# A change to a kernel

A Trainium2 kernel in raw Bass. Each change is traced through the code before it is run; then its result is given, and at the end why.

## The inputs

From the reference program:

~~~python
D_MODEL = 1024
BATCH = 1
SEQ = 1024
DEPTH = 1
CHUNK = 64
HEAD_DIM = 64
N_HEADS_A = 8
N_KV_A = 2
GROUP_A = N_HEADS_A // N_KV_A
N_HEADS_B = 8
WIDTH_A = N_HEADS_A * HEAD_DIM
KV_WIDTH_A = N_KV_A * HEAD_DIM
WIDTH_B = N_HEADS_B * HEAD_DIM
MIX_WIDTH = WIDTH_A + WIDTH_B
WINDOW = 128
WIN_CHUNKS = WINDOW // CHUNK
BAND = WIN_CHUNKS * CHUNK
NUM_BUCKETS = 32
MAX_DISTANCE = 128
Q_BLOCK = 128
EPS = 1e-6
NEG_INF = -1e30
IN_SIZES = (WIDTH_A, KV_WIDTH_A, KV_WIDTH_A, WIDTH_A, WIDTH_B, WIDTH_B, WIDTH_B, WIDTH_B, N_HEADS_B)
IN_WIDTH = sum(IN_SIZES)
SPLITS = tuple(int(v) for v in np.cumsum(IN_SIZES)[:-1])
kernel_name = "hymba_swa_sinks_fox_gated_hybrid"
_drawn_inputs = setup_inputs
def setup_inputs(seed: int = 0) -> dict:
    key = jax.random.key(seed)
    ks = jax.random.split(key, 12)
    f32 = jnp.float32
    x = jax.random.normal(ks[0], (BATCH, SEQ, D_MODEL), f32)
    norm_gain = 1.0 + 0.05 * jax.random.normal(ks[1], (DEPTH, D_MODEL), f32)
    w_in = jax.random.normal(ks[2], (DEPTH, D_MODEL, IN_WIDTH), f32) * D_MODEL ** -0.5
    b_forget = 1.0 + 0.1 * jax.random.normal(ks[3], (DEPTH, N_HEADS_B), f32)
    q_norm_a = 1.0 + 0.05 * jax.random.normal(ks[4], (DEPTH, HEAD_DIM), f32)
    k_norm_a = 1.0 + 0.05 * jax.random.normal(ks[5], (DEPTH, HEAD_DIM), f32)
    q_norm_b = 1.0 + 0.05 * jax.random.normal(ks[6], (DEPTH, HEAD_DIM), f32)
    k_norm_b = 1.0 + 0.05 * jax.random.normal(ks[7], (DEPTH, HEAD_DIM), f32)
    sinks = 0.5 * jax.random.normal(ks[8], (DEPTH, N_HEADS_A), f32)
    rel_bias_table = 0.5 * jax.random.normal(ks[9], (NUM_BUCKETS, N_HEADS_A), f32)
    w_out = jax.random.normal(ks[10], (DEPTH, MIX_WIDTH, D_MODEL), f32) * MIX_WIDTH ** -0.5
    return {"x": x, "norm_gain": norm_gain, "w_in": w_in, "b_forget": b_forget,
            "q_norm_a": q_norm_a, "k_norm_a": k_norm_a, "q_norm_b": q_norm_b, "k_norm_b": k_norm_b,
            "sinks": sinks, "rel_bias_table": rel_bias_table, "w_out": w_out}
def setup_inputs(seed=0):
    import zlib
    import numpy as np
    out = dict(_drawn_inputs(seed))
    spreads = {}
    factors = {'b_forget': 4.281,
     'q_norm_a': 8.0,
     'k_norm_a': 8.0,
     'q_norm_b': 6.853,
     'k_norm_b': 7.403,
     'sinks': 8.0,
     'rel_bias_table': 2.797}
    for name, (base, spread) in spreads.items():
        noise = np.random.default_rng([zlib.crc32(name.encode()), seed]).standard_normal(out[name].shape)
        drawn = base * np.exp(spread * noise) if base else spread * noise
        out[name] = __import__('jax').numpy.asarray(drawn.astype(out[name].dtype))
    for name, factor in factors.items():
        out[name] = (out[name] * factor).astype(out[name].dtype)
    return out
~~~

## The kernel

This version passes the check below. Parts that the changes do not touch are left out, as marked.

~~~python
from contextlib import ExitStack
import numpy as np
import concourse.bass as bass
from concourse import mybir
F32 = mybir.dt.float32
F32R = mybir.dt.float32r
BF16 = mybir.dt.bfloat16
ALU = mybir.AluOpType
ACT = mybir.ActivationFunctionType
AX = mybir.AxisListType
P = 128
SEQ = 1024
DM = 1024
HD = 64
NH = 8
WID = NH * HD
NT = SEQ // P
NK = DM // P
NP = NH // 2
PAIR = 2 * HD
CHUNK = 64
KEYS_A = 192
BUCKETS = 32
TOEP = 320
EPS = 1e-6
BIG = 1e30
KV = 2 * 2 * HD
QA, KA, GA, QB, KB, VB, GB, FB = 0, 512, 768, 1280, 1792, 2304, 2816, 3328
CHUNKS = [QA, QB, KB, VB, GA, GB]
BANKS = 4
TILE_B = [7, 1, 5, 3, 6, 0, 4, 2]
TILES_A = NP * NT
SCORES_A = 2 * TILES_A
TURNS_A = TILES_A // 2
BATCHES_A = TILES_A // 4
LAG = 2
def hybrid_layer(nc, x, norm_gain, w_in, b_forget, q_norm_a, k_norm_a, q_norm_b, k_norm_b,
                 sinks, rel_table, w_out, one_hot, toep_dram, c_dram, out):
    with ExitStack() as ctx:
        at = [16512]
        def place(name, shape, dt, offset=None):
            size = int(np.prod(shape[1:])) * (2 if dt == BF16 else 4)
            o = at[0] if offset is None else offset
            if offset is None:
                at[0] += (size + 31) // 32 * 32
            return nc.alloc_sbuf_tensor_at(name, shape, dt, offset=o)
        def region(size):
            o = at[0]
            at[0] += size
            return o
        def sem(name):
            return ctx.enter_context(nc.semaphore(name))
# ... lines 53 to 83 left out
        v_diag = place("v_diag", [P, 2 * NT, 2, PAIR], F32, r_vb)
        prob_a = place("prob_a", [P, 4, 3 * PAIR], F32, r_raw)
        pT_a = place("pT_a", [P, 4, 3 * PAIR], F32, r_raw + 6144)
        hT_spare = place("hT_spare", [P, NT, 2, 512], F32, r_hhi)
        q_raw = hT_spare[:, 0:2, 1, :]
# ... lines 89 to 96 left out
        k_raw = [k_raw0[:, :, :], hT_spare[:, 6:8, 1, :]]
        c_keys = place("c_keys", [P, 2, SEQ], F32, r_raw + 8192)
        prob_big = place("prob_big", [P, 2, SEQ], F32, r_work)
        prob_small = place("prob_small", [P, 2, SEQ // 2], F32, r_work + 8192)
# ... lines 101 to 103 left out
        wo_raw = place("wo_raw", [P, DM], F32, r_vabias)
        yT_hi = place("yT_hi", [P, 2, NK, P], F32R, r_raw)
        yT_lo = place("yT_lo", [P, 2, NK, P], F32R, r_raw + 8192)
        x_res = place("x_res", [P, 2, DM], F32, r_qk + 32768)
        o_sb = place("o_sb", [P, 2, DM], F32, r_qk + 32768 + 8192)
        ident = place("ident", [P, P], F32)
        flip = place("flip", [P, P], F32, r_vb + 2048)
        ident_h = place("ident_h", [P, P], BF16)
        mask_h = place("mask_h", [P, P], BF16)
        hot = place("hot", [BUCKETS, TOEP], F32, r_vb)
        bf = place("bf", [P, NH], F32, r_vb + 3072)
        table = place("table", [BUCKETS, NH], F32, r_vb + 3584)
        small = place("small", [P, 176], F32)
        cols = [0]
        def columns(n):
            cols[0] += n
            return small[:, cols[0] - n:cols[0]]
        f_tok = columns(NT * NH).rearrange("p (t h) -> p t h", t=NT)
        g_raw, g_sc = columns(4), columns(4)
        sink = columns(NH)
        eps_t = columns(1)
        x_ss, x_rt, x_rs = columns(NT), columns(NT), columns(NT)
        ss, rt, rs = (columns(2 * NH).rearrange("p (t h) -> p t h", t=2) for _ in range(3))
        mx, den, rd, es = (small[:, 16 * i:16 * i + 16] for i in range(4))
        dt_ = columns(16)
        ps = nc.alloc_psum_tensor("ps", [P, 8, 512], F32)
        def bank_a(u):
            return 6 if u == 1 else 2 * (u % 2)
        def head_probs(u, h):
            c0 = 0 if u % NT else 1
            return prob_a[:, u % 4, :].rearrange("p (c w k) -> p c w k", c=3, w=2)[:, c0:3, h, :]
        def y_bank(t, b):
            return 2 if (t, b) == (0, 0) else 4 + 2 * (t % 2) + b
        def y_count(t, b):
            return {(1, 0): 2, (0, 1): 3}.get((t, b), 2 * t + b + 1)
        def prob_b(u):
            n = (TILE_B[u % 8] + 1) * P
            return (prob_big if u % 2 == 0 else prob_small)[:, (u // 2) % 2, 0:n]
        def scores_b(u):
            b = 0 if u % 2 == 0 else 2 + (u // 2) % 2
            return ps[:, b:b + 2 - u % 2, :].rearrange("p b s -> p (b s)")
        def slot_b(u):
            return 8 * ((u // 8) % 2) + TILE_B[u % 8]
        def is_last(p):
            return isinstance(p, int) and p == NP
        s_x = [sem(f"x_in{i}") for i in range(4)]
        s_gain = sem("gain_in")
        s_w = [sem("w_half0_in"), sem("w_half1_in")]
        s_small, s_bf = sem("small_in"), sem("forget_bias_in")
        s_hot = sem("hot_in")
        s_toepw, s_toepr, s_cw = sem("toep_out"), sem("toep_in"), sem("c_out")
        s_ck, s_wo = sem("c_keys_in"), sem("wo_in")
        s_xr = [sem("x_res_in0"), sem("x_res_in1")]
        s_o = [sem("out_stored0"), sem("out_stored1")]
        s_cst, s_zero = sem("constants_set"), sem("consts_base")
        s_xsq, s_xrt, s_xrs, s_xn = sem("x_squared"), sem("x_root"), sem("x_rstd"), sem("x_normed")
        s_xT, s_hhi, s_hlo = sem("x_turned"), sem("hT_hi_set"), sem("hT_lo_set")
        s_whi, s_wlo, s_wused = sem("w_hi_set"), sem("w_lo_set"), sem("w_slice_used")
        s_proj, s_evac = sem("projected"), sem("projection_read")
        s_sq, s_ss, s_rt, s_rs = sem("squared"), sem("squares_summed"), sem("root_set"), sem("rstd_set")
        s_T, s_Te = sem("qk_turned"), sem("qk_stored")
        s_gsc = sem("gains_scaled")
        s_f, s_fT, s_fa, s_fd = sem("f_tok_set"), sem("f_turned"), sem("f_act"), sem("f_dve")
        s_tb, s_tbe, s_fl, s_fle, s_bias = (sem("toep_row_made"), sem("toep_row_set"), sem("bias_flipped"),
# ... lines 168 to 171 left out
        s_khi, s_klo, s_qhi, s_qlo = sem("k_hi_set"), sem("k_lo_set"), sem("q_hi_set"), sem("q_lo_set")
        s_S, s_L, s_E = sem("scores_made"), sem("scores_biased"), sem("exponentials_set")
        s_PT0, s_PT1 = sem("probs_turned0"), sem("probs_turned1")
        s_pa, s_pd = sem("probs_T_by_act"), sem("probs_T_by_dve")
        s_O, s_y = sem("pv_made"), sem("y_written")
        s_ee, s_dt, s_rd = sem("sink_exp"), sem("denominator_set"), sem("denominator_inverted")
# ... lines 178 to 182 left out
        def f32(ap):
            return ap.bitcast(F32)
        def chunk_cols(n):
            return CHUNKS[n - 1]
        @block.sync
        def _(sp):
            def load_x(t):
                if t >= 4:
                    sp.wait_ge(s_xT, 2 * (t - 4) + 2)
                sp.dma_start(xs[:, t % 4, :], x[t * P:(t + 1) * P, :]).then_inc(s_x[t % 4], 16)
            def load_w(n, half):
                if n >= 1:
                    sp.wait_ge(s_wlo, NK * (n - 1) + 4 * half + 4)
                c = chunk_cols(n)
                sp.dma_start(w_raw[:, 4 * half:4 * half + 4, :],
                             w_in[512 * half:512 * half + 512, c:c + 512].rearrange("(k p) c -> p k c", p=P)
                             ).then_inc(s_w[half], 16)
# ... lines 200 to 227 left out
            def head_rows(r):
                return slice(r * HD, (r + 1) * HD)
            def stage_b(p, r):
                for half in range(2):
                    for dst, which in ((k_raw[r], 2), (q_raw, 1)):
                        src = qkT[head_rows(r), which, bass.ds(p, 1), :].rearrange("p a (c s) -> p (a c) s", c=2)
                        sp.dma_start(dst[head_rows(half), :, :], src).then_inc(s_st[r], 16)
                sp.dma_start(c_keys[:, r:r + 1, :], c_dram[bass.ds(p * 2 + r, 1), :].partition_broadcast(P)
                             ).then_inc(s_st[r], 16)
            def load_wo(k):
                sp.dma_start(wo_raw[:, :], w_out[bass.ds(k * P, P), :]).then_inc(s_wo, 16)
# ... lines 239 to 262 left out
            with sp.Fori(1, NP) as p:
                sp.wait_ge(s_L, p * 16 + 57)
                stage_b(p, 0)
                sp.wait_ge(s_wolo, p * 2 - 1)
                load_wo(p * 2 - 1)
                sp.wait_ge(s_L, p * 16 + 65)
                stage_b(p, 1)
                sp.wait_ge(s_wolo, p * 2)
# ... lines 271 to 308 left out
            def wait_next(semaphore, q, step, known):
                if known is None:
                    pool.wait_ge(semaphore, q)
                    pool.reg_add(q, q, step)
                else:
                    pool.wait_ge(semaphore, known)
            def split_q(r, known=True):
                wait_next(s_st[r], (staged0, staged1)[r], 80, 80 if known else None)
                nc.gpsimd.tensor_copy(q_hl[r], q_raw).then_inc(s_qhi, 1)
                wait_next(s_qhi, q_his, 1, r + 1 if known else None)
                low = q_hl[r][HD:P, :, :]
                nc.gpsimd.tensor_tensor(low, q_raw[HD:P, :, :], f32(low), ALU.subtract).then_inc(s_qlo, 1)
                wait_next(s_qlo, q_los, 1, r + 1 if known else None)
            def split_wo(k):
                hi, lo = (w[:, bass.ds(k, 1), :].rearrange("p a c -> p (a c)") for w in (wo_hi, wo_lo))
                wait_next(s_wo, parts, 16, 16 * (k + 1) if isinstance(k, int) else None)
                nc.gpsimd.tensor_copy(hi, wo_raw[:, :]).then_inc(s_wohi, 1)
                pool.wait_ge(s_wohi, k + 1)
                nc.gpsimd.tensor_tensor(lo, wo_raw[:, :], f32(hi), ALU.subtract).then_inc(s_wolo, 1)
# ... lines 328 to 335 left out
                split_wo(p * 2)
            split_wo(NK - 1)
        @block.scalar
        def _(act):
            def split_hi(n, cols, ks):
                for k in ks:
                    if isinstance(n, int) and n == 0:
                        act.wait_ge(s_w[k // 4], 32)
                    else:
                        act.wait_ge(s_w[k // 4], n * 16 + 32)
                        if k < NK - 1:
                            act.wait_ge(s_wused, n * (NK - 1) + (k - NK + 2))
                        else:
                            act.wait_ge(s_proj, n * NT)
                    nc.scalar.copy(w_hi[:, k, 0:cols], w_raw[:, k, 0:cols]).then_inc(s_whi, 1)
            def square_x(t):
                act.wait_ge(s_x[t % 4], 16 * (t // 4 + 1))
                nc.scalar.activation(x_sq[:, :], xs[:, t % 4, :], ACT.Square,
                                     accum_out=x_ss[:, t:t + 1]).then_inc(s_xsq, 1)
                act.wait_ge(s_xsq, t + 1)
                if t == 0:
                    act.wait_ge(s_gsc, 1)
                nc.scalar.activation(x_rt[:, t:t + 1], x_ss[:, t:t + 1], ACT.Sqrt, scale=1.0 / DM,
                                     bias=eps_t[:, 0:1]).then_inc(s_xrt, 1)
            def hT_high(t):
                for b in range(2):
                    act.wait_ge(s_xT, 2 * t + b + 1)
                    nc.scalar.copy(hT_hi[:, t, 4 * b:4 * b + 4, :],
                                   ps[:, 6 + b, :].rearrange("p (k c) -> p k c", k=4)).then_inc(s_hhi, 1)
            def square(j, t, groups):
                act.wait_ge(s_proj, j + 1)
                if not (isinstance(j, int) and j < 2):
                    act.wait_ge(s_ss, j - 1)
                nc.scalar.activation(sq[:, t % 2, 0:groups * HD], ps[:, t % BANKS, 0:groups * HD],
                                     ACT.Square).then_inc(s_sq, 1)
            def root(j, t, groups):
                act.wait_ge(s_ss, j + 1)
                nc.scalar.activation(rt[:, t % 2, 0:groups], ss[:, t % 2, 0:groups], ACT.Sqrt, scale=1.0 / HD,
                                     bias=eps_t[:, 0:1]).then_inc(s_rt, 1)
            def norm_roots(j, t, groups):
                square(j, t, groups)
                root(j, t, groups)
            def store_ka(j):
                act.wait_ge(s_T, j + 1)
                nc.scalar.activation(kTa[:, :, j * P:(j + 1) * P],
                                     ps[:, 4 + j % 2, 0:2 * P].rearrange("p (g c) -> p g c", g=2),
                                     ACT.Copy, scale=g_sc[:, 3:4]).then_inc(s_Te, 1)
            def store_qk(which, j, t):
                act.wait_ge(s_T, j + 1)
                nc.scalar.activation(qkT[:, bass.ds(which, 1), :, t * P:(t + 1) * P].rearrange("p a b c -> p (a b) c"),
                                     ps[:, 4 + t % 2, :].rearrange("p (g c) -> p g c", g=NP),
                                     ACT.Copy, scale=g_sc[:, bass.ds(which, 1)]).then_inc(s_Te, 1)
            square_x(0)
            split_hi(0, KV + NH, range(4))
            for s in range(NT + 2):
                if s < NT:
                    hT_high(s)
                if s == 0:
                    square_x(1)
                    split_hi(0, KV + NH, range(4, NK))
                if s >= 2:
                    root(s - 2, s - 2, 2)
                if s == LAG + 2:
                    act.wait_ge(s_gsc, 2)
                if s >= LAG + 2:
                    store_ka(s - 2 - LAG)
                if s + 2 < NT:
                    square_x(s + 2)
                if s == NT:
                    split_hi(1, 512, range(NK))
                if 1 <= s <= NT:
                    square(s - 1, s - 1, 2)
            for t in range(NT):
                if t == NT - 1:
                    split_hi(2, 512, [NK - 1])
                norm_roots(NT + t, t, NH)
                if t == NT - 2:
                    split_hi(2, 512, range(NK - 1))
                if t < LAG:
# ... lines 415 to 417 left out
                if t == 3:
                    act.wait_ge(s_fd, 2)
                    nc.scalar.activation(fe[:, :], fe[:, :], ACT.Exp).then_inc(s_fa, 1)
                    act.wait_ge(s_fa, 1)
                    nc.scalar.activation(fe[:, :], fe[:, :], ACT.Ln, bias=1.0).then_inc(s_fa, 1)
            act.wait_ge(s_cw, 16)
            with act.Fori(2, 4) as n:
                for t in range(NT):
                    j = n * NT + t
                    if t == NT - 1:
                        split_hi(n + 1, 512, [NK - 1])
                    norm_roots(j, t, NH)
                    if t == NT - 2:
                        split_hi(n + 1, 512, range(NK - 1))
                    if t < LAG:
                        store_qk(n - 2, j - LAG, NT - LAG + t)
                    else:
                        store_qk(n - 1, j - LAG, t - LAG)
            def exp_scores(p, u, base, pr, slot):
                act.wait_ge(s_L, p * 16 + (base + u + 1))
                nc.scalar.activation(pr, pr, ACT.Exp, scale=-1.0, bias=mx[:, slot:slot + 1],
                                     accum_out=den[:, slot:slot + 1]).then_inc(s_E, 1)
            def store_probs_a(u):
                act.wait_ge(s_PT0, u // 2 + 1)
                if u >= 4:
                    act.wait_ge(s_O, u - 3)
                o = 0 if u % NT else P
                nc.scalar.copy(pT_a[:, u % 4, o:3 * P], ps[:, 4, o:3 * P]).then_inc(s_pa, 1)
            for s in range(TILES_A + 2):
                if s % 2 == 0 and s >= 2:
                    store_probs_a(s - 2)
                if s < TILES_A:
                    for h in range(2):
                        exp_scores(0, 2 * s + h, 0, head_probs(s, h), (2 * s + h) % 16)
                if s < LAG:
                    store_qk(2, 4 * NT - LAG + s, NT - LAG + s)
                if s % 4 == 0 and s >= 4:
                    b = s // 4 - 1
                    for h in range(2):
                        own = slice(8 * (b % 2) + h, 8 * (b % 2) + 8, 2)
                        head = 2 * (b // 2) + h
                        nc.scalar.activation(es[:, own], mx[:, own], ACT.Exp, bias=sink[:, head:head + 1]).then_inc(s_ee, 1)
            def split_high(p, r, half):
                act.wait_ge(s_st[r], p * 80 + 80)
                nc.scalar.copy(k_hi[r][:, half, :], k_raw[r][:, half, :]).then_inc(s_khi, 1)
            split_hi(5, 512, range(NK))
            for t in range(2 * NT):
                if t == NT - 1:
                    split_hi(6, 512, [NK - 1])
                act.wait_ge(s_proj, 5 * NT + t + 1)
                if t >= 2:
                    act.wait_ge(s_evac, 5 * NT + t - 1)
                nc.scalar.activation(ge[:, t % 2, :], ps[:, t % BANKS, :], ACT.Sigmoid).then_inc(s_ge, 1)
                if t == NT + 5:
# ... lines 472 to 475 left out
            def store_probs_b(p, u):
                nb = min(4, TILE_B[u % 8] + 1)
                act.wait_ge(s_PT0, p * 16 + (TURNS_A + u + 1))
                act.wait_ge(s_O, p * 16 + (TILES_A + u - 1))
                nc.scalar.copy(pT_b[:, u % 2, 0:nb, :],
                               ps[:, 4, 0:nb * P].rearrange("p (k c) -> p k c", k=nb)).then_inc(s_pa, 1)
            def attend_b(p, units):
                for u in units:
                    if not (u in (0, 1) and isinstance(p, int)):
                        store_probs_b(p, u - 2)
                    exp_scores(p, u, SCORES_A, prob_b(u), slot_b(u))
                    if u % 8 in (4, 5) and not is_last(p):
                        split_high(p, 0 if u < 0 else 1, u % 2)
            attend_b(0, range(8))
            with act.Fori(1, NP) as p:
                attend_b(p, range(-8, 8))
            attend_b(NP, range(-8, 0))
            def yT_high(t, b):
                act.wait_ge(s_yT, y_count(t, b))
                if t >= 2:
                    act.wait_ge(s_op, 2 * (t - 2) + 2)
                nc.scalar.copy(yT_hi[:, t % 2, 4 * b:4 * b + 4, :],
                               ps[:, y_bank(t, b), :].rearrange("p (k c) -> p k c", k=4)).then_inc(s_yhi, 1)
            yT_high(0, 0)
# ... lines 500 to 508 left out
        def _(dve):
            nc.vector.memset(eps_t[:, :], EPS).then_inc(s_gsc, 1)
            def scale_gains():
                dve.wait_ge(s_small, 80)
                nc.vector.tensor_scalar(g_sc[:, 0:2], g_raw[:, 0:2], -(HD ** -0.5), None, ALU.mult)
                nc.vector.tensor_copy(g_sc[:, 2:4], g_raw[:, 2:4])
                nc.vector.tensor_scalar(bias_a[:, :, KEYS_A], sink[:, :], -1.0, None, ALU.mult).then_inc(s_gsc, 1)
            def split_lo(n, cols, ks):
                for k in ks:
                    dve.wait_ge(s_whi, n * NK + (k + 1))
                    nc.vector.tensor_tensor(w_lo[:, k, 0:cols], w_raw[:, k, 0:cols], f32(w_hi[:, k, 0:cols]),
                                            ALU.subtract).then_inc(s_wlo, 1)
            def norm_x(t):
                dve.wait_ge(s_xrt, t + 1)
                nc.vector.reciprocal(x_rs[:, t:t + 1], x_rt[:, t:t + 1]).then_inc(s_xrs, 1)
                dve.wait_ge(s_xrs, t + 1)
                if t == 0:
                    dve.wait_ge(s_gain, 16)
                nc.vector.scalar_tensor_tensor(out=xs[:, t % 4, :], in0=xs[:, t % 4, :], scalar=x_rs[:, t:t + 1],
                                               in1=gain_row[:, :], op0=ALU.mult, op1=ALU.mult).then_inc(s_xn, 1)
            def hT_low(t):
                for b in range(2):
                    dve.wait_ge(s_hhi, 2 * t + b + 1)
                    nc.vector.tensor_tensor(hT_lo[:, t, 4 * b:4 * b + 4, :],
                                            ps[:, 6 + b, :].rearrange("p (k c) -> p k c", k=4),
                                            f32(hT_hi[:, t, 4 * b:4 * b + 4, :]), ALU.subtract).then_inc(s_hlo, 1)
            def sum_squares(j, t, groups):
                dve.wait_ge(s_sq, j + 1)
                nc.vector.tensor_reduce(ss[:, t % 2, 0:groups],
                                        sq[:, t % 2, 0:groups * HD].rearrange("p (g d) -> p g d", d=HD),
                                        AX.X, ALU.add).then_inc(s_ss, 1)
            def rstd(j, t, groups):
                dve.wait_ge(s_rt, j + 1)
                nc.vector.reciprocal(rs[:, t % 2, 0:groups], rt[:, t % 2, 0:groups]).then_inc(s_rs, 1)
                dve.wait_ge(s_rs, j + 1)
            def scaled(j, t, between=None):
                sum_squares(j, t, NH)
                if between is not None:
                    between()
                rstd(j, t, NH)
                dve.wait_ge(s_T, j - 3)
                nc.vector.tensor_tensor(qn[:, t % 4, :].rearrange("p (g d) -> p g d", d=HD),
                                        ps[:, t % BANKS, :].rearrange("p (g d) -> p g d", d=HD),
                                        rs[:, t % 2, :].unsqueeze(2).to_broadcast([P, NH, HD]),
                                        ALU.mult).then_inc(s_evac, 1)
            def chunk0_tile(j):
                rstd(j, j, 2)
                nc.vector.tensor_copy(v_a[:, j, :], ps[:, j % BANKS, P:2 * P])
                nc.vector.tensor_tensor(f_tok[:, j, :], ps[:, j % BANKS, KV:KV + NH], bf[:, :], ALU.add).then_inc(s_f, 1)
                if j >= 4:
                    dve.wait_ge(s_T, j - 3)
                for twice in range(2):
                    last = nc.vector.tensor_tensor(
                        qn[:, j % 4, 0:256].rearrange("p (g w d) -> p g w d", g=2, w=2)[:, :, twice, :],
                        ps[:, j % BANKS, 0:P].rearrange("p (g d) -> p g d", d=HD),
                        rs[:, j % 2, 0:2].unsqueeze(2).to_broadcast([P, 2, HD]), ALU.mult)
                last.then_inc(s_evac, 1)
            norm_x(0)
            split_lo(0, KV + NH, range(4))
            for s in range(NT + 2):
                if s < NT:
                    hT_low(s)
                if s == 0:
                    norm_x(1)
                    split_lo(0, KV + NH, range(4, NK))
                if s == 2:
                    dve.wait_ge(s_bf, 16)
                if s >= 2:
                    chunk0_tile(s - 2)
                if s + 2 < NT:
                    norm_x(s + 2)
                if s == 3:
                    scale_gains()
                    dve.wait_ge(s_tb, 1)
                    nc.vector.tensor_scalar(toep_row[:, :], ps[0:NH, 5, 0:TOEP], -1.0, None,
                                            ALU.mult).then_inc(s_tbe, 1)
                if s == NT:
                    split_lo(1, 512, range(NK))
                if 1 <= s <= NT:
                    sum_squares(s - 1, s - 1, 2)
            for t in range(NT - 1):
                scaled(NT + t, t)
                if t == NT - 2:
                    split_lo(2, 512, range(NK))
                if t == 1:
                    for half in range(2):
                        dve.wait_ge(s_fT, half + 1)
                        last = nc.vector.tensor_copy(fz[:, half * 512:half * 512 + 512], ps[0:NH, 6 + half, :])
                    last.then_inc(s_fd, 1)
                    dve.wait_ge(s_fd, 1)
                    nc.vector.scalar_tensor_tensor(out=fe[:, :], in0=fz[:, :], scalar=-1.0, in1=fz[:, :],
                                                   op0=ALU.mult, op1=ALU.min).then_inc(s_fd, 1)
                    nc.vector.memset(f_ones[:, :], 1.0)
                if t == 4:
                    dve.wait_ge(s_fa, 2)
                    nc.vector.scalar_tensor_tensor(out=fz[:, :], in0=fz[:, :], scalar=0.0, in1=fe[:, :],
                                                   op0=ALU.min, op1=ALU.subtract).then_inc(s_fd, 1)
                    dve.wait_ge(s_fd, 3)
                    nc.vector.tensor_tensor_scan(c_row[:, :], f_ones[:, :], fz[:, :], 0.0,
                                                 ALU.mult, ALU.add).then_inc(s_fd, 1)
                if t in (4, 5):
                    for i in range(2 * (t - 4), 2 * (t - 4) + 2):
# ... lines 611 to 625 left out
            def next_scores():
                dve.wait_ge(s_S, scored)
                dve.reg_add(scored, scored, 1)
            def head_of(which, p, r):
                return (qkT[:, which, bass.ds(p, 1), :].rearrange("p a s -> p (a s)")
                        .rearrange("p (t c) -> p t c", c=PAIR)[:, :, r * HD:(r + 1) * HD])
            def finish_a(b):
                c = slice(8 * (b % 2), 8 * (b % 2) + 8)
                dve.wait_ge(s_ee, 2 * b + 2)
                nc.vector.tensor_tensor(dt_[:, c], den[:, c], es[:, c], ALU.add).then_inc(s_dt, 1)
                dve.wait_ge(s_dt, b + 1)
                nc.vector.reciprocal(rd[:, c], dt_[:, c]).then_inc(s_rd, 1)
                dve.wait_ge(s_rd, b + 1)
                dve.wait_ge(s_O, 4 * b + 4)
                y = qkT[:, 0, b // 2, 512 * (b % 2):512 * (b % 2) + 512]
                nc.vector.tensor_tensor(y.rearrange("p (c d) -> p c d", d=HD),
                                        ps[:, 6 + b % 2, :].rearrange("p (c d) -> p c d", d=HD),
                                        rd[:, c].unsqueeze(2).to_broadcast([P, 8, HD]), ALU.mult).then_inc(s_y, 1)
            def least_scores_a(u):
                c0 = 0 if u % NT else CHUNK
                for h in range(2):
                    head, slot = 2 * (u // NT) + h, (2 * u + h) % 16
                    scores, bias = (a.rearrange("p (c k) -> p c k", k=CHUNK) for a in (
                        ps[:, bank_a(u) + h, c0:KEYS_A], bias_a[:, head, c0:KEYS_A]))
                    next_scores()
                    nc.vector.tensor_tensor_reduce(
                        head_probs(u, h), scores, bias, 1.0, bias_a[:, head, KEYS_A:KEYS_A + 1],
                        ALU.add, ALU.min, mx[:, slot:slot + 1]).then_inc(s_L, 1)
            for s in range(TILES_A + 3):
                if s % 4 == 3 and s >= 7:
                    finish_a(s // 4 - 1)
                if s == 0:
                    dve.wait_ge(s_wlo, 5 * NK)
                    scaled(4 * NT - 1, NT - 1, lambda: least_scores_a(0))
                elif s < TILES_A:
                    if s >= 4:
                        dve.wait_ge(s_PT0 if s % 2 == 0 else s_PT1, (s - 4) // 2 + 1)
                    least_scores_a(s)
                if s % 2 == 1 and 3 <= s < TILES_A + 2:
                    u = s - 2
                    dve.wait_ge(s_PT1, u // 2 + 1)
                    if u >= 4:
                        dve.wait_ge(s_O, u - 3)
                    nc.vector.tensor_copy(pT_a[:, u % 4, :], ps[:, 5, 0:3 * P]).then_inc(s_pd, 1)
            finish_a(BATCHES_A - 1)
            def split_low(p, r, half):
                dve.wait_ge(s_khi, p * 4 + (2 * r + half + 1))
                nc.vector.tensor_tensor(k_lo[r][:, half, :], k_raw[r][:, half, :], f32(k_hi[r][:, half, :]),
                                        ALU.subtract).then_inc(s_klo, 1)
# ... lines 675 to 701 left out
            def finish_b(p, g):
                pair, r, odd = p if g >= 0 else p - 1, (g // 2) % 2, 1 - g % 2
                def own(tiles):
                    return tiles.rearrange("p (t o) d -> p t o d", o=2)[:, :, odd, :]
                dve.wait_ge(s_O, p * 16 + (TILES_A + 4 * g + 4))
                d, q = (a[:, 8 * r:8 * r + 8].rearrange("p (t o) -> p t o", o=2)[:, :, odd] for a in (den, rd))
# ... lines 708 to 713 left out
                gate = own(gate_b[:, :, bass.ds(pair * PAIR + r * HD, HD)])
                nc.vector.tensor_tensor(y, y, gate, ALU.mult).then_inc(s_y, 1)
            def store_probs_b(p, u):
                nb = TILE_B[u % 8] - 3
                dve.wait_ge(s_PT1, p * 8 + (TURNS_A + u // 2 + 1))
                dve.wait_ge(s_O, p * 16 + (TILES_A + u - 1))
                nc.vector.tensor_copy(pT_b[:, u % 2, 4:4 + nb, :],
                                      ps[:, 5, 0:nb * P].rearrange("p (k c) -> p k c", k=nb)).then_inc(s_pd, 1)
            def attend_b(p, units):
                for u in units:
                    lead = isinstance(p, int) and u >= 0
                    if u % 4 == 3 and not (lead and u < 7):
                        finish_b(p, (u - 7) // 4)
                    r, n = (u // 8) % 2, (TILE_B[u % 8] + 1) * P
                    if not (lead and u < 4):
                        dve.wait_ge(s_PT0, p * 16 + (TURNS_A + u - 3))
                        if u % 2 == 0:
                            dve.wait_ge(s_PT1, p * 8 + (TURNS_A + u // 2 - 1))
                    next_scores()
                    nc.vector.tensor_tensor_reduce(
                        prob_b(u), scores_b(u)[:, 0:n], c_keys[:, r, 0:n], 1.0, 3e38, ALU.add, ALU.min,
                        mx[:, slot_b(u):slot_b(u) + 1]).then_inc(s_L, 1)
                    if u % 2 == 0 and not (lead and u < 2):
                        store_probs_b(p, u - 2)
                    if u % 8 in (5, 6) and not is_last(p):
                        split_low(p, 0 if u < 0 else 1, (u + 1) % 2)
            dve.wait_ge(s_evac, 7 * NT)
            attend_b(0, range(8))
            with dve.Fori(1, NP) as p:
                attend_b(p, range(-8, 8))
            attend_b(NP, range(-8, 0))
            def yT_low(t, b):
                dve.wait_ge(s_yhi, y_count(t, b))
                nc.vector.tensor_tensor(yT_lo[:, t % 2, 4 * b:4 * b + 4, :],
                                        ps[:, y_bank(t, b), :].rearrange("p (k c) -> p k c", k=4),
                                        f32(yT_hi[:, t % 2, 4 * b:4 * b + 4, :]), ALU.subtract).then_inc(s_ylo, 1)
            yT_low(0, 0)
            store_probs_b(NP, -2)
            yT_low(1, 0)
            finish_b(NP, -1)
            yT_low(0, 1)
            for t in range(NT + 1):
# ... lines 756 to 759 left out
                if t >= 1:
# ... lines 761 to 764 left out
                    for b in range(2):
                        dve.wait_ge(s_op, 2 * r + b + 1)
                        nc.vector.tensor_tensor(o_sb[:, r % 2, 512 * b:512 * b + 512], ps[:, 2 * (r % 2) + b, :],
                                                x_res[:, r % 2, 512 * b:512 * b + 512], ALU.add).then_inc(s_osb, 1)
        @block.tensor
        def _(pe):
            def turn(dst, src):
                return nc.tensor.transpose(dst, src, ident[:, :])
            def turn_x(t):
                pe.wait_ge(s_xn, t + 1)
                if t == 0:
                    pe.wait_ge(s_cst, 4)
                for b in range(2):
                    if t >= 1:
                        pe.wait_ge(s_hlo, 2 * (t - 1) + b + 1)
                    for k in range(4):
                        last = turn(ps[:, 6 + b, k * P:(k + 1) * P], xs[:, t % 4, (4 * b + k) * P:(4 * b + k + 1) * P])
                    last.then_inc(s_xT, 1)
            def project(n, t, j, cols, first):
                if not (first and t < BANKS):
                    pe.wait_ge(s_evac, j - BANKS + 1)
                for k in range(NK):
# ... lines 787 to 789 left out
                    for i, (h, w) in enumerate(((hT_hi, w_hi), (hT_hi, w_lo), (hT_lo, w_hi))):
                        mm = nc.tensor.matmul(ps[:, t % BANKS, 0:cols], h[:, t, k, :], w[:, k, 0:cols],
                                              start=(k == 0 and i == 0), stop=(k == NK - 1 and i == 2))
                    if t == NT - 1 and k < NK - 1:
                        mm.then_inc(s_wused, 1)
                mm.then_inc(s_proj, 1)
            def turn_qk(j, t, blocks, early=False):
                pe.wait_ge(s_evac, j + 1)
                if not early:
                    pe.wait_ge(s_Te, j - 1)
                for g in range(blocks):
                    last = turn(ps[:, 4 + t % 2, g * P:(g + 1) * P], qn[:, t % 4, g * P:(g + 1) * P])
                last.then_inc(s_T, 1)
            for s in range(NT + 1):
                if s < NT:
# ... lines 805 to 816 left out
            for t in range(NT):
# ... lines 818 to 823 left out
                if t == 0:
                    pe.wait_ge(s_f, NT)
                    for i in range(NT):
                        last = turn(ps[0:NH, 6 + i // 4, (i % 4) * P:(i % 4 + 1) * P], f_tok[:, i, :])
                        if i % 4 == 3:
                            last.then_inc(s_fT, 1)
                if t in (3, 5):
                    if t == 3:
# ... lines 832 to 839 left out
            with pe.Fori(2, 4) as n:
                for t in range(NT):
                    j = n * NT + t
                    project(n, t, j, 512, False)
                    turn_qk(j - LAG, (t - LAG) % NT, NP)
            def scores_a(u):
                p, t = u // NT, u % NT
                k0, c0 = (t * P - CHUNK, 0) if t else (0, CHUNK)
                if u in (0, 3):
                    pe.wait_ge(s_evac, 3 * NT + 6 if u == 0 else 4 * NT)
                elif u == 1:
                    pe.wait_ge(s_fle, NP)
                else:
                    pe.wait_ge(s_L, 2 * u - 2)
                for h in range(2):
                    rows = slice(h * HD, (h + 1) * HD)
                    nc.tensor.matmul(ps[:, bank_a(u) + h, c0:KEYS_A], qkT[rows, 0, p, t * P:(t + 1) * P],
                                     kTa[rows, p // 2, k0:(t + 1) * P], start=True, stop=True).then_inc(s_S, 1)
            def turn_probs_a(u):
                pe.wait_ge(s_E, 2 * u + 2)
                if u < 2:
                    pe.wait_ge(s_Te, 4 * NT - 1 + u)
                else:
                    pe.wait_ge(s_pa if u % 2 == 0 else s_pd, u // 2)
                for c in range(0 if u % NT else 1, 3):
                    last = turn(ps[:, 4 + u % 2, c * P:(c + 1) * P], prob_a[:, u % 4, c * P:(c + 1) * P])
                last.then_inc(s_PT0 if u % 2 == 0 else s_PT1, 1)
            def weigh_a(u):
                p, t, b = u // NT, u % NT, u // 4
                pe.wait_ge(s_pa if u % 2 == 0 else s_pd, u // 2 + 1)
                if u % 4 == 0 and b >= 2:
                    pe.wait_ge(s_y, b - 1)
                if u == 0:
                    pe.wait_ge(s_vd, 128)
                c0 = 0 if t else 1
                for c in range(c0, 3):
                    last = nc.tensor.matmul(ps[:, 6 + b % 2, (u % 4) * PAIR:(u % 4 + 1) * PAIR],
                                            pT_a[:, u % 4, c * P:(c + 1) * P], v_diag[:, 2 * t - 1 + c, p // 2, :],
                                            start=(c == c0), stop=(c == 2))
                last.then_inc(s_O, 1)
            for s in range(TILES_A + 3):
                if s == 0:
                    scores_a(0)
                if s + 1 < TILES_A:
                    scores_a(s + 1)
                if s < LAG:
                    turn_qk(4 * NT - LAG + s, NT - LAG + s, NP)
                elif s < TILES_A + 2:
                    turn_probs_a(s - 2)
                if s >= 3:
                    weigh_a(s - 3)
            with pe.Fori(4, 7) as n:
                for t in range(NT):
                    project(n, t, n * NT + t, 512, False)
            def scores_b_made(p, u, lead):
                r, i = (u // 8) % 2, TILE_B[u % 8]
                if u % 8 == 0:
                    pe.wait_ge(s_qlo, p * 2 + (u // 8 + 1))
                    pe.wait_ge(s_klo, p * 4 + (2 * (u // 8) + 2))
                if lead and u in (0, 1, 3):
                    pe.wait_ge(s_evac, 7 * NT - 2 + (u + 1) // 2)
                else:
                    pe.wait_ge(s_L, p * 16 + (SCORES_A + u - (1 if u % 2 == 0 else 3)))
                q = q_hl[r][:, i // 4, (i % 4) * P:(i % 4 + 1) * P]
                n, banks = (i + 1) * P, scores_b(u)
                for c in range(0, n, 512):
                    w = min(512, n - c)
                    for k in (k_hi, k_lo):
                        nc.tensor.matmul(banks[:, c:c + w], q, k[r][:, c // 512, 0:w],
                                         start=(k is k_hi), stop=(k is k_lo))
                nc.tensor.matmul(banks[:, i * P:n], ident_h[:, :], mask_h[:, :],
                                 start=False, stop=True, skip_group_check=True).then_inc(s_S, 1)
            def turn_probs_b(p, u):
                nb = TILE_B[u % 8] + 1
                pe.wait_ge(s_E, p * 16 + (SCORES_A + u + 1))
                pe.wait_ge(s_pa, p * 16 + (TURNS_A + u))
                for k in range(min(4, nb)):
                    last = turn(ps[:, 4, k * P:(k + 1) * P], prob_b(u)[:, k * P:(k + 1) * P])
                last.then_inc(s_PT0, 1)
                if nb > 4:
                    pe.wait_ge(s_pd, p * 8 + (TURNS_A + u // 2))
                    for k in range(4, nb):
                        last = turn(ps[:, 5, (k - 4) * P:(k - 3) * P], prob_b(u)[:, k * P:(k + 1) * P])
                    last.then_inc(s_PT1, 1)
            def weigh_b(p, u):
                i = TILE_B[u % 8]
                pe.wait_ge(s_pa, p * 16 + (TURNS_A + u + 1))
                if i > 3:
                    pe.wait_ge(s_pd, p * 8 + (TURNS_A + u // 2 + 1))
                if u % 4 == 0:
                    pe.wait_ge(s_y, p * 4 + (BATCHES_A + u // 4 - 1))
                pair = p if u >= 0 else p - 1
                o = ps[:, 6 + (u // 4) % 2, (i // 2) * PAIR:(i // 2 + 1) * PAIR]
                for k in range(i + 1):
                    last = nc.tensor.matmul(o, pT_b[:, u % 2, k, :], v_b[:, k, bass.ds(pair * PAIR, PAIR)],
                                            start=(k == 0), stop=(k == i))
                last.then_inc(s_O, 1)
            def attend_b(p, units):
                for u in units:
                    lead = isinstance(p, int) and u >= 0
                    scores_b_made(p, u, lead)
                    if not (lead and u < 2):
                        turn_probs_b(p, u - 2)
                    if not (lead and u < 3):
                        weigh_b(p, u - 3)
            attend_b(0, range(8))
            with pe.Fori(1, NP) as p:
                attend_b(p, range(-8, 8))
            attend_b(NP, range(-8, 0))
            def turn_y(t, b):
                if t >= 2:
                    pe.wait_ge(s_ylo, y_count(t - 2, b))
                for k in range(4):
                    last = turn(ps[:, y_bank(t, b), k * P:(k + 1) * P], qkT[:, b, k, t * P:(t + 1) * P])
                last.then_inc(s_yT, 1)
            def out_product(t, b, part):
                for k in range(4 * part, 4 * part + 4):
                    if t == 0 and b == 0:
                        pe.wait_ge(s_wolo, k + 1)
                    for i, (y, w) in enumerate(((yT_hi, wo_hi), (yT_hi, wo_lo), (yT_lo, wo_hi))):
                        mm = nc.tensor.matmul(ps[:, 2 * (t % 2) + b, :], y[:, t % 2, k, :],
                                              w[:, k, 512 * b:512 * b + 512],
                                              start=(k == 0 and i == 0), stop=(k == NK - 1 and i == 2))
                return mm
            pe.wait_ge(s_L, SCORES_A + 16 * NP - 2)
            turn_y(0, 0)
            turn_probs_b(NP, -2)
# ... lines 967 to 991 left out
def bucket_one_hot():
    rel = np.arange(TOEP) - (KEYS_A - 1)
    half, exact = BUCKETS // 2, BUCKETS // 4
    n = np.abs(rel)
    f = np.float32
    large = exact + (np.log(np.maximum(n, 1).astype(f) / f(exact)) / f(np.log(16.0)) * f(half - exact)).astype(np.int32)
    bucket = np.where(rel > 0, half, 0) + np.where(n < exact, n, np.minimum(large, half - 1))
    return (bucket[None, :] == np.arange(BUCKETS)[:, None]).astype(np.float32)
def kernel(**inputs):
    import concourse.bacc as bacc
# ... lines 1002 to 1009 left out
    args = [nc.dram_tensor(n, a.shape, F32, kind="ExternalInput").ap() for n, a in arrays.items()]
    toep_dram = nc.dram_tensor("toep_rows", (NH, TOEP), F32).ap()
    c_dram = nc.dram_tensor("c_rows", (NH, SEQ), F32).ap()
    out = nc.dram_tensor("out_0_dram", (SEQ, DM), F32, kind="ExternalOutput").ap()
    hybrid_layer(nc, *args, toep_dram, c_dram, out)
    r = run_bass_kernel_spmd(nc, [arrays], core_ids=[0])
    return r.results[0]["out_0_dram"][None]
~~~

## The check

Each version is built for the chip and then run in the instruction-level simulator with its race detector on. The run must end, and the outputs must be finite and agree with the reference within bounds. A version can fail by a data race, a semaphore race, a deadlock, NaN or inf, wrong values, a read of memory that it has not written, or a refusal by the build. The simulator fills memory that was never written with NaN and refuses most reads of bytes that still belong to an earlier tile.

## Change 1, to the kernel above

~~~diff
--- before.py
+++ after.py
@@ -121,7 +121,7 @@
         f_tok = columns(NT * NH).rearrange("p (t h) -> p t h", t=NT)
         g_raw, g_sc = columns(4), columns(4)
         sink = columns(NH)
-        eps_t = columns(1)
+        eps_t, eps_root = columns(1), columns(1)
         x_ss, x_rt, x_rs = columns(NT), columns(NT), columns(NT)
         ss, rt, rs = (columns(2 * NH).rearrange("p (t h) -> p t h", t=2) for _ in range(3))
         mx, den, rd, es = (small[:, 16 * i:16 * i + 16] for i in range(4))
@@ -129,6 +129,8 @@
         ps = nc.alloc_psum_tensor("ps", [P, 8, 512], F32)
         def bank_a(u):
             return 6 if u == 1 else 2 * (u % 2)
+        def turn_bank_a(u):
+            return 7 if u == 0 else 4 + u % 2
         def head_probs(u, h):
             c0 = 0 if u % NT else 1
             return prob_a[:, u % 4, :].rearrange("p (c w k) -> p c w k", c=3, w=2)[:, c0:3, h, :]
@@ -139,8 +141,8 @@
         def prob_b(u):
             n = (TILE_B[u % 8] + 1) * P
             return (prob_big if u % 2 == 0 else prob_small)[:, (u // 2) % 2, 0:n]
-        def scores_b(u):
-            b = 0 if u % 2 == 0 else 2 + (u // 2) % 2
+        def scores_b(u, lead):
+            b = 2 + (u // 2) % 2 if u % 2 else 6 if lead and u == 2 else 0
             return ps[:, b:b + 2 - u % 2, :].rearrange("p b s -> p (b s)")
         def slot_b(u):
             return 8 * ((u // 8) % 2) + TILE_B[u % 8]
@@ -353,8 +355,6 @@
                 nc.scalar.activation(x_sq[:, :], xs[:, t % 4, :], ACT.Square,
                                      accum_out=x_ss[:, t:t + 1]).then_inc(s_xsq, 1)
                 act.wait_ge(s_xsq, t + 1)
-                if t == 0:
-                    act.wait_ge(s_gsc, 1)
                 nc.scalar.activation(x_rt[:, t:t + 1], x_ss[:, t:t + 1], ACT.Sqrt, scale=1.0 / DM,
                                      bias=eps_t[:, 0:1]).then_inc(s_xrt, 1)
             def hT_high(t):
@@ -385,13 +385,15 @@
                 nc.scalar.activation(qkT[:, bass.ds(which, 1), :, t * P:(t + 1) * P].rearrange("p a b c -> p (a b) c"),
                                      ps[:, 4 + t % 2, :].rearrange("p (g c) -> p g c", g=NP),
                                      ACT.Copy, scale=g_sc[:, bass.ds(which, 1)]).then_inc(s_Te, 1)
+            act.wait_ge(s_gsc, 1)
+            nc.scalar.activation(eps_root[:, :], eps_t[:, :], ACT.Sqrt)
             square_x(0)
             split_hi(0, KV + NH, range(4))
+            square_x(1)
             for s in range(NT + 2):
                 if s < NT:
                     hT_high(s)
                 if s == 0:
-                    square_x(1)
                     split_hi(0, KV + NH, range(4, NK))
                 if s >= 2:
                     root(s - 2, s - 2, 2)
@@ -442,7 +444,7 @@
                 if u >= 4:
                     act.wait_ge(s_O, u - 3)
                 o = 0 if u % NT else P
-                nc.scalar.copy(pT_a[:, u % 4, o:3 * P], ps[:, 4, o:3 * P]).then_inc(s_pa, 1)
+                nc.scalar.copy(pT_a[:, u % 4, o:3 * P], ps[:, turn_bank_a(u), o:3 * P]).then_inc(s_pa, 1)
             for s in range(TILES_A + 2):
                 if s % 2 == 0 and s >= 2:
                     store_probs_a(s - 2)
@@ -565,11 +567,11 @@
                 last.then_inc(s_evac, 1)
             norm_x(0)
             split_lo(0, KV + NH, range(4))
+            norm_x(1)
             for s in range(NT + 2):
                 if s < NT:
                     hT_low(s)
                 if s == 0:
-                    norm_x(1)
                     split_lo(0, KV + NH, range(4, NK))
                 if s == 2:
                     dve.wait_ge(s_bf, 16)
@@ -731,7 +733,7 @@
                             dve.wait_ge(s_PT1, p * 8 + (TURNS_A + u // 2 - 1))
                     next_scores()
                     nc.vector.tensor_tensor_reduce(
-                        prob_b(u), scores_b(u)[:, 0:n], c_keys[:, r, 0:n], 1.0, 3e38, ALU.add, ALU.min,
+                        prob_b(u), scores_b(u, lead)[:, 0:n], c_keys[:, r, 0:n], 1.0, 3e38, ALU.add, ALU.min,
                         mx[:, slot_b(u):slot_b(u) + 1]).then_inc(s_L, 1)
                     if u % 2 == 0 and not (lead and u < 2):
                         store_probs_b(p, u - 2)
@@ -857,12 +859,12 @@
                                      kTa[rows, p // 2, k0:(t + 1) * P], start=True, stop=True).then_inc(s_S, 1)
             def turn_probs_a(u):
                 pe.wait_ge(s_E, 2 * u + 2)
-                if u < 2:
-                    pe.wait_ge(s_Te, 4 * NT - 1 + u)
-                else:
+                if u == 1:
+                    pe.wait_ge(s_Te, 4 * NT)
+                elif u >= 2:
                     pe.wait_ge(s_pa if u % 2 == 0 else s_pd, u // 2)
                 for c in range(0 if u % NT else 1, 3):
-                    last = turn(ps[:, 4 + u % 2, c * P:(c + 1) * P], prob_a[:, u % 4, c * P:(c + 1) * P])
+                    last = turn(ps[:, turn_bank_a(u), c * P:(c + 1) * P], prob_a[:, u % 4, c * P:(c + 1) * P])
                 last.then_inc(s_PT0 if u % 2 == 0 else s_PT1, 1)
             def weigh_a(u):
                 p, t, b = u // NT, u % NT, u // 4
@@ -898,10 +900,10 @@
                     pe.wait_ge(s_klo, p * 4 + (2 * (u // 8) + 2))
                 if lead and u in (0, 1, 3):
                     pe.wait_ge(s_evac, 7 * NT - 2 + (u + 1) // 2)
-                else:
+                elif not (lead and u == 2):
                     pe.wait_ge(s_L, p * 16 + (SCORES_A + u - (1 if u % 2 == 0 else 3)))
                 q = q_hl[r][:, i // 4, (i % 4) * P:(i % 4 + 1) * P]
-                n, banks = (i + 1) * P, scores_b(u)
+                n, banks = (i + 1) * P, scores_b(u, lead)
                 for c in range(0, n, 512):
                     w = min(512, n - c)
                     for k in (k_hi, k_lo):
@@ -937,7 +939,12 @@
             def attend_b(p, units):
                 for u in units:
                     lead = isinstance(p, int) and u >= 0
-                    scores_b_made(p, u, lead)
+                    if not (lead and u == 3):
+                        scores_b_made(p, u, lead)
+                    if lead and u == 2:
+                        scores_b_made(p, 3, lead)
+                    if lead and u == 3:
+                        pe.wait_ge(s_L, SCORES_A + 3)
                     if not (lead and u < 2):
                         turn_probs_b(p, u - 2)
                     if not (lead and u < 3):
~~~

### Trace

1. The hunks in order:
 - `eps_t, eps_root = columns(1), columns(1)`: one more column of `small`.
 - `turn_bank_a(u)`: PSUM bank 7 for `u == 0`, else `4 + u % 2`.
 - `scores_b(u, lead)`: banks 6 and 7 for the leading `u == 2`.
 - Scalar, `square_x`: the `s_gsc` wait leaves. It reappears before a new Sqrt into `eps_root`, and `square_x(1)` moves before the loop.
 - Scalar, `store_probs_a`: reads `turn_bank_a(u)`.
 - Vector: `norm_x(1)` moves before the loop, and the scores read takes `lead`.
 - Tensor, `turn_probs_a`: `u == 0` loses its `s_Te` wait and writes bank 7.
 - Tensor, `scores_b_made`: the leading `u == 2` loses its `s_L` wait.
 - Tensor, `attend_b`: the leading scores 3 are issued during `u == 2`, and a wait `s_L >= SCORES_A + 3` appears at `u == 3`.

2. Columns of `small`, 176 wide: `f_tok` 64, gains 8 (72), `sink` 8 (80), eps pair 2 (82), x statistics 24 (106), `ss, rt, rs` 48 (154), `dt_` 16 (170). It fits. The aliases `mx, den, rd, es` cover columns 0 to 63, which lie inside `f_tok` as before, and the new column is 81. No overlap.

3. Early Sqrt. `act.wait_ge(s_gsc, 1)` precedes the read of `eps_t`, and `memset(eps_t)` carries the increment. Nothing printed reads `eps_root`, so its missing increment orders nothing that is needed. Later users of `eps_t` follow the same wait on the same queue. Closed.

4. Does moving `square_x(1)` and `norm_x(1)` form a cycle? ScalarE order becomes `square_x(0)`, `split_hi` k 0..3, `square_x(1)`, `hT_high(0)`. `square_x(1)` waits `s_x[1] >= 16`, and `load_x(1)` has no wait because `t < 4`. VectorE order becomes `norm_x(0)`, `split_lo` k 0..3 (`s_whi` 1..4), `norm_x(1)` (`s_xrt >= 2`), `hT_low(0)`. Every producer of `s_whi` and `s_xrt` here stands earlier on ScalarE. `xs` slot 1 is separate from slot 0. The counts `s_xsq`, `s_xrt`, `s_xrs`, `s_xn` still run 1, 2 in order. No cycle.

5. Bank 7 at `turn_probs_a(0)`: who used it before? `bank_a(1)` returns 6, and `scores_a(1)` writes `ps[:, bank_a(u) + h, c0:KEYS_A]`. For u = 1, t = 1, c0 = 0: head 0 goes to bank 6 columns 0..191, head 1 to bank 7 columns 0..191. `turn_probs_a(0)` runs c = 1, 2 because `0 % NT` is 0, so it writes bank 7 columns 128..383. Columns 128..191 are common, on all 128 partitions.

6. The reader of those scores is `least_scores_a(1)` on VectorE at s = 1. Its two reductions wait for s_S 3 and 4 through `next_scores()` and raise `s_L` to 3 and 4. Bank 7 is free only after `s_L >= 4`. Does TensorE know that before the turn?

 TensorE, printed order:
 - s = 0: `scores_a(0)`, `scores_a(1)`, `turn_qk(30)`.
 - s = 1: `scores_a(2)` waits `s_L >= 2`; `turn_qk(31)` waits `s_evac >= 32` and `s_Te >= 30`.
 - s = 2: `scores_a(3)` takes the branch `u in (0, 3)` and waits `s_evac >= 32`, not `s_L`. Then `turn_probs_a(0)` waits `s_E >= 2` only.

7. Could `s_E >= 2` imply `s_L >= 4`? ScalarE at s = 0 runs `exp_scores` for base+u = 0 and 1, waiting `s_L >= 1` and `s_L >= 2`, and raises `s_E` to 1 and 2. The waits for `s_L` 3 and 4 belong to s = 1 and come after. So it implies `s_L >= 2` at most.

 Could `s_evac >= 32` imply it? VectorE at s = 0 runs `scaled(31, 7, lambda: least_scores_a(0))`. The increment to 32 sits on the `tensor_tensor` at its end, before `least_scores_a(1)` on that queue. Later reductions are not covered. `s_Te >= 30` is an older ScalarE store and carries nothing about them.

 So the turn can write bank 7 while VectorE is still reducing tile 1, with no semaphore chain between the two. The two intervals are close: once `s_evac` is 32, VectorE has two 192-element reductions to do, while TensorE has four transposes, two matmuls, then the turn. The Trainium skill's PSUM page says a TensorE write and a VectorE access to one bank and quadrant at once raise a collision, and that the hardware does not arbitrate. The overlap is also in the same bytes, so the values of head 1 of tile 1 can be destroyed before they are read.

8. Is the neighbouring bank 6 guarded? `weigh_a(0)` writes bank 6 at s = 3 and waits `s_pa >= 1`. ScalarE raises that in `store_probs_a(0)` at s = 2, after the exponentials of s = 1, which waited `s_L >= 4`. So that path carries the read; the new turn precedes it.

9. The dropped `s_Te` wait for u = 0. Bank 4 held `turn_qk(30)`. It is next written by `turn_probs_a(2)`, after the wait `s_Te >= 32` in `turn_probs_a(1)`. Closed. `weigh_a(4)`, the first PV product into bank 7, waits `s_pa >= 3`, later than the ScalarE read in `store_probs_a(0)`. Closed.

10. Leading B scores 2: tile 5, n = 768, banks 6 and 7, 512 + 256 columns. The previous reader is `finish_a(7)` on bank 7 and `finish_a(6)` on bank 6. Is that read over? At u = 0 TensorE waits `s_klo >= 2`; `s_klo` is raised only by `split_low`, which is defined after the `finish_a(BATCHES_A - 1)` call on the strictly FIFO VectorE queue. Its first calls are in left-out lines, but cannot precede the definition. The read is over.

11. The next writer of bank 6 is `weigh_b(0)`. The added `pe.wait_ge(s_L, SCORES_A + 3)` is 67, reached when VectorE has reduced u = 2. That reduction needs only scores 2, and `store_probs_b(0)` stands behind it, so there is no deadlock. Scores are still made in the order 0, 1, 2, 3, so `scored` matches. Scores 4 wait `s_L >= 67` for bank 0, which u = 0 left earlier. Closed. Inside `Fori`, `lead` is false, so banks and waits are the old ones.

12. Ranking: the only open fault is step 7, an unordered write-after-read in bank 7 between `turn_probs_a(0)` and the second reduction of `least_scores_a(1)`. It lacks an ordering on every schedule, and the race detector sees it before any value is compared. Wrong values would be a consequence, and nothing in the other hunks fails earlier. The forecast is a data race.

Verdict before the run: it fails with a data race (chance of passing: 4 in 100).

### Result

The version failed with a data race.

~~~text
PsumBankConflict: PSUM bank conflict (core 0): PE WRITE(ps) and the earlier DVE READ(ps) both use PSUM bank 7, partitions 0-31, and nothing orders them: the earlier instruction is DVE instruction #216 and engine PE is only synchronized with DVE instructions through #213.
Prior Instruction I-1866 : DVE TENSOR_TENSOR_REDUCE_ADD_MIN out=[dt.float32@prob_a_73_set+448:[[1536, 128], [128, 3], [1, 64]], dt.float32@small_99_set+3:[[176, 128], [1, 1]]] in=[dt.float32@ps_set+3584:[[4096, 128], [1, 192]], dt.float32@bias_a_58_set+193:[[1544, 128], [1, 192]], dt.float32@bias_a_58_set+385:[[1544, 128], [1, 1]], 1] isa_opcode=174 verify=True op_name=TENSOR_TENSOR_REDUCE_ADD_MIN rd1_en=True subdim=0 shape=CustomDveShape.TTSS imm2=0.0 row=1 perf_max=0 stateful=False 
Current Instruction I-3704 :  PE Matmult wait:S[exponentials_set]>=2 out=[dt.float32@ps_set+3712:[[4096, 128], [1, 128]]] in=[dt.float32@ident_92_set:[[128, 128], [1, 128]], dt.float32@prob_a_73_set+128:[[1536, 128], [1, 128]]] start_tensor_calc=True stop_tensor_calc=True is_transpose=True tile_size=(128, 128) tile_position=(0, 0) 
~~~

## Trying a fix

Step 7 found this: DVE #216, bias slice head 1, is the second reduction of `least_scores_a(1)`; PE I-3704 is `turn_probs_a(0)`, column 128 of bank 7, waiting only `s_E >= 2`. The turn must wait for `s_L >= 4`; waiting there leaves `scores_a(3)` free.

~~~diff
--- before.py
+++ after.py
@@ -860,5 +860,7 @@
             def turn_probs_a(u):
                 pe.wait_ge(s_E, 2 * u + 2)
-                if u == 1:
+                if u == 0:
+                    pe.wait_ge(s_L, 4)
+                elif u == 1:
                     pe.wait_ge(s_Te, 4 * NT)
                 elif u >= 2:
~~~

The fourth `s_L` increment belongs to the second reduction of tile 1, so the bank 7 turn follows it. Its scores were issued at TensorE step 0 and VectorE needs no probability turn before it, so no cycle arises. The early scores 2 in banks 6 and 7 rely on left-out `split_low` calls following `finish_a`; that ordering and the `s_L >= 67` guard look sound. A hidden fault there is the remaining risk. Chance of passing: 92 in 100.

The patched version passed the check.

The run confirms that `s_L >= 4` orders the bank 7 turn behind both reductions of tile 1. The patch cures the fault with no more order than the shared bank needs, giving up the overlap of that turn with the second reduction. The same wait before `scores_a(3)` would also hold those scores. No other hunk was tested alone, the first `split_low` calls are left out, and the patched version was not run on a chip.

## Why change 1 failed

Two engines may use one PSUM bank in one quadrant only in an order that semaphores give. Before the change the first turn wrote bank 4 after `s_Te >= 31`, away from tile 1's scores. The Trainium skill's PSUM page says that the hardware raises `PSUM_COLLISION` without arbitrating, so a chip is exposed too. Whether the accesses would overlap in time there was not run.

The trace in hindsight. The forecast of a data race was right, and steps 5 to 7 decided it. Step 7's closeness of the two intervals is an estimate of time that the run did not measure; the missing order does not depend on it. Step 10 leaned partly on calls of `split_low` in left-out lines, but the place of its definition carries the argument. The patched version keeps every hunk of the change, so the check met no failure in the moved `norm_x(1)`, the early Sqrt or the leading B scores in banks 6 and 7.

To carry over. When a PSUM result is moved to another bank, whether or not its old wait is kept, list the last readers of the new bank and check that the waits before the first write order it after each of them, directly or through a chain of waits, as `s_L >= 4` does here and `s_E >= 2` does not.
